# A change to a kernel

A Trainium2 kernel in Tile for eight cores. Each change is traced through the code before it is run; then its result is given, and at the end why.

## The inputs

From the reference program:

~~~python
D_MODEL = 1024
BATCH = 1
SEQ = 2048
DEPTH = 1
MIX_WIDTH = D_MODEL
GLA_WIDTH = MIX_WIDTH // 2
GMLP_WIDTH = MIX_WIDTH - GLA_WIDTH
GLA_HEADS = 4
GLA_DV = GLA_WIDTH // GLA_HEADS
GLA_DK = GLA_DV // 2
GLA_KEY_WIDTH = GLA_HEADS * GLA_DK
GLA_LOWRANK = 16
GLA_TAU = 16.0
GLA_CHUNK = 64
GMLP_GROUPS = 4
GMLP_GROUP_DIM = GMLP_WIDTH // GMLP_GROUPS
GMLP_CHUNK = 128
D_FF = int(math.ceil(8 * D_MODEL / 3 / 256) * 256)
EPS = 1e-6
PROJ_SIZES = [GLA_KEY_WIDTH, GLA_KEY_WIDTH, GLA_WIDTH, GLA_WIDTH,
              GLA_LOWRANK, GLA_LOWRANK, 2 * GMLP_WIDTH]
PROJ_WIDTH = sum(PROJ_SIZES)
PROJ_SPLITS = [int(v) for v in np.cumsum(PROJ_SIZES)[:-1]]
kernel_name = "hybrid_gla_gmlp_encoder_block"
_first_inputs = setup_float32
_narrow_inputs = setup_float32
~~~

The reference program's inputs, by name, type and shape, before any split over the cores:

~~~text
x: bfloat16 [1, 2048, 1024]
norm1_g: bfloat16 [1, 1024]
w_in: bfloat16 [1, 1024, 2592]
w_decay_f: bfloat16 [1, 16, 256]
b_decay_f: bfloat16 [1, 256]
w_decay_b: bfloat16 [1, 16, 256]
b_decay_b: bfloat16 [1, 256]
gla_norm_g: bfloat16 [1, 512]
gmlp_ln_g: bfloat16 [1, 512]
gmlp_ln_b: bfloat16 [1, 512]
w_spatial: bfloat16 [1, 4, 128, 128]
b_spatial: bfloat16 [1, 4, 128]
w_out: bfloat16 [1, 1024, 1024]
norm2_g: bfloat16 [1, 1024]
w_gate: bfloat16 [1, 1024, 2816]
w_up: bfloat16 [1, 1024, 2816]
w_down: bfloat16 [1, 2816, 1024]
final_norm_g: bfloat16 [1024]
~~~

## The kernel

This version passes the check below. Parts that the changes do not touch are left out, as marked.

~~~python
import numpy as np
import ml_dtypes
from contextlib import ExitStack
from concourse import bass, mybir
from concourse.libnrt import (
    PhysicalAddress,
    get_dma_mask_from_physical,
    logical_to_physical_core_id,
)
BF = mybir.dt.bfloat16
F32 = mybir.dt.float32
U16 = mybir.dt.uint16
ACT = mybir.ActivationFunctionType
ALU = mybir.AluOpType
ENG = mybir.EngineType
EPS = 1e-6
NW = 18
def input_shard_spec():
    return {"x": (None, ("core_a", "core_b", "hbm"), None)}
def _core_tables():
    m = np.ones((8, 2, 8, 8), np.float32)
    v = np.zeros((8, 2, 8), np.float32)
    for r in range(8):
        for j in range(8):
            v[r, 0, j] = j < r
            v[r, 1, j] = j > r
            for i in range(8):
                m[r, 0, j, i] = not j < i < r
                m[r, 1, j, i] = not r < i < j
    return np.concatenate([m.reshape(8, 128), v.reshape(8, 16)], axis=1)
def _constants():
    s = np.arange(128)[:, None]
    t = np.arange(128)[None, :]
# ... lines 34 to 38 left out
    ex = np.zeros((128, 2, 2, 8))
    cm = [(s[:, 0] <= 63) * 1.0, (s[:, 0] >= 64) * 1.0]
    for d in range(2):
        near, far = (0, 1) if d == 0 else (1, 0)
# ... lines 43 to 52 left out
def kernel(tc, ins, outs):
# ... lines 54 to 56 left out
    sy, act, dve, pe, pool = nc.sync, nc.scalar, nc.vector, nc.tensor, nc.gpsimd
# ... lines 58 to 61 left out
    with ExitStack() as es:
        es.enter_context(tc.manual_schedule(engines={ENG.PE, ENG.Activation, ENG.DVE, ENG.Pool, ENG.SP}))
        cst = es.enter_context(tc.sbuf_pool(name="cst", bufs=1))
# ... lines 65 to 68 left out
        ga = ga_cm.__enter__()
        ps = es.enter_context(tc.psum_pool(name="ps", bufs=6))
        psh = es.enter_context(tc.psum_pool(name="psh", bufs=2))
        def P(shape=(128, 512), dtype=F32, hold=False):
            pl = psh if hold else ps
            return pl.tile(list(shape), dtype, name="hold" if hold else "mm")
        xs = wk.tile([128, 2, 1024], BF, name="xs")
        warm = cst.tile([128, 512], BF, name="warm")
        dve.memset(warm[:], 0.0)
        cb = cst.tile([128, 544], BF, name="cb")
        gv_rows = cst.tile([24, 128], BF, name="gv_rows")
        wdec = cst.tile([97, 512], BF, name="wdec")
        dve.memset(wdec[:], 0.0)
        ident = cst.tile([128, 128], BF, name="ident")
# ... lines 83 to 89 left out
        w_in = ins["w_in"][0]
        def follow(ld, after):
            if after is not None:
                tc.add_manual_dep(ld.ins, after.ins.name, mybir.DependencyInfo(
                    mybir.DependencyClass.Sync, mybir.DependencyReason.DATA), reason="exchange first")
        def load_cols(w, c0, after=None):
            t = wp.tile([128, 8, 256], BF, name="w")
            follow(sy.dma_start(
                out=t[:], in_=w[:, c0 : c0 + 256].rearrange("(k p) n -> p k n", p=128)
            ), after)
            return t
        def load_wide(w, k0, c0, nk=4, nn=512, after=None):
            t = wp.tile([128, nk, nn], BF, name="w")
            follow(sy.dma_start(
                out=t[:],
                in_=w[k0 * 128 : (k0 + nk) * 128, c0 : c0 + nn].rearrange("(k p) n -> p k n", p=128),
            ), after)
            return t
        wv = []
        wlr = cst.tile([128, 8, 32], BF, name="wlr")
        for h in range(2):
            t = wp.tile([128, 4, 512], BF, name="w")
            wv.append(t)
            for k2 in range(2):
                r0 = 512 * h + 256 * k2
                sy.dma_start(out=t[:, 2 * k2 : 2 * k2 + 2, :],
                             in_=w_in[r0 : r0 + 256, 512:1024].rearrange("(k p) n -> p k n", p=128))
                if h == 0 and k2 == 0:
                    sy.dma_start(out=wlr[:], in_=w_in[:, 1536:1568].rearrange("(k p) n -> p k n", p=128))
        sy.dma_start(out=cb[:], in_=consts[:, :])
        wkk = load_cols(w_in, 256)
        wq = load_cols(w_in, 0)
        wsp = cst.tile([128, 4, 128], BF, name="wsp")
        bsp = cst.tile([128, 512], BF, name="bsp")
        lnb = cst.tile([128, 512], BF, name="lnb")
        sy.dma_start(out=wsp[:], in_=ins["w_spatial"][0].rearrange("g i j -> i g j"))
        sy.dma_start(out=lnb[:], in_=ins["gmlp_ln_b"][:, :].to_broadcast([128, 512]))
        sy.dma_start(out=bsp[:], in_=ins["b_spatial"][:, :, :].rearrange("l g i -> l (g i)").to_broadcast([128, 512]))
        pool.dma_start(out=wdec[0:16, 0:256], in_=ins["w_decay_f"][0])
        pool.dma_start(out=wdec[16:32, 256:512], in_=ins["w_decay_b"][0])
        pool.dma_start(out=wdec[96:97, 0:256], in_=ins["b_decay_f"][:, :])
        pool.dma_start(out=wdec[96:97, 256:512], in_=ins["b_decay_b"][:, :])
        ex0 = ga.tile([128, 8], U16, name="ex0")
        ev0 = ga.tile([128, 8, 8], U16, name="ev0")
        ex = ga.tile([128, 512], U16, name="ex")
        ev = ga.tile([128, 8, 512], U16, name="ev")
        cx = ExitStack()
        cc = cx.enter_context(tc.collective(replica_groups=groups, sems=2, shared_outs=[ev0[:], ev[:]]))
        pool.dma_start(out=gv_rows[8:16, :], in_=ins["norm2_g"][:, :].rearrange("l (k p) -> (l k) p", p=128))
        pool.dma_start(out=gv_rows[16:20, :], in_=ins["gla_norm_g"][:, :].rearrange("l (k p) -> (l k) p", p=128))
        pool.dma_start(out=gv_rows[20:24, :], in_=ins["gmlp_ln_g"][:, :].rearrange("l (k p) -> (l k) p", p=128))
        tab = cst.tile([128, 144], F32, name="tab")
        pool.dma_start(out=tab[:], in_=table[bass.ds(pid, 1), :].to_broadcast([128, 144]))
        wgv = [load_wide(w_in, 4 * h, 2080) for h in range(2)]
        wgu = [load_cols(w_in, 1568 + 256 * h) for h in range(2)]
        dmat = [cb[:, 0:128], cb[:, 128:256]]
        msk = cb[:, 256:512].rearrange("p (d t) -> p d t", d=2)
        excol = cb[:, 512:544].rearrange("p (n d c) -> p n d c", n=2, d=2)
        onesb = cst.tile([128, 128], BF, name="onesb")
        dve.memset(onesb[:], 1.0)
        epst = cst.tile([128, 1], F32, name="epst")
        dve.memset(epst[:], EPS)
        lnq = cst.tile([128, 1], F32, name="lnq")
        dve.memset(lnq[:], float(np.log(0.125)))
        sameb = {}
        for u in (64, 32):
            sameb[u] = cst.tile([128, u], BF, name=f"same{u}")
        same = cst.tile([128, 4, 32], F32, name="same")
        mh = cst.tile([128, 1], F32, name="mh")
        dve.memset(mh[:], -0.5)
        mark = cst.tile([1, 1], F32, name="mark")
        lrT = cst.tile([97, 256], BF, name="lrT")
        dve.memset(lrT[96:97, :], 1.0)
        def same_tokens():
            for u in (64, 32):
                dve.tensor_copy(sameb[u][:], ident[:, 0:u])
                for b in range(1, 128 // u):
                    dve.tensor_add(sameb[u][:], sameb[u][:], ident[:, b * u : (b + 1) * u])
            dve.tensor_copy(same[:], sameb[32][:].rearrange("p (o t) -> p o t", o=1).to_broadcast([128, 4, 32]))
        wps = P()
        def spin(n):
            for _ in range(n):
                pe.matmul(wps[:], warm[:, 0:128], warm[:], start=True, stop=True)
        spin(5)
        junk = wk.tile([128, 1024], BF, name="junk")
        lo, hi = slice(0, 512), slice(512, 1024)
        def sumsq_act(dst, src, cs):
            act.activation(junk[:, cs], src, ACT.Square, accum_out=dst)
        rs1 = wk.tile([128, 2], F32, name="rs1")
        dg1 = wk.tile([128, 2, 128], BF, name="dg1")
# ... lines 180 to 182 left out
        g1 = cst.tile([128, 8], F32, name="g1")
        dve.tensor_copy(g1[:], g1_ps[:])
        hT = ga.tile([128, 8, 256], BF, name="hT")
        xT = wk.tile([128, 8, 256], BF, name="xT")
        tps = {}
        for t in range(2):
            ts = slice(t * 128, (t + 1) * 128)
            for half in range(2):
                pt = tps[t, half] = P((128, 4, 128))
                for kk in range(4):
                    k = 4 * half + kk
                    pe.matmul(pt[:, kk, :], xs[:, t, k * 128 : (k + 1) * 128], ident[:], start=True, stop=True)
                if (t, half) != (0, 1):
                    ks = slice(4 * half, 4 * half + 4)
                    dve.tensor_tensor(hT[:, ks, ts], pt[:],
                                      g1[:, ks].rearrange("p (k o) -> p k o", o=1).to_broadcast([128, 4, 128]), ALU.mult)
                else:
                    for kk in range(4):
                        act.mul(hT[:, 4 + kk, ts], pt[:, kk, :], g1[:, 4 + kk : 5 + kk])
        sumsq_act(rs1[:, 1:2], xs[:, 1, :], slice(0, 1024))
        act.activation(rs1[:], rs1[:], ACT.Ln, bias=epst[:], scale=1.0 / 1024)
        act.activation(rs1[:], rs1[:], ACT.Exp, scale=-0.5)
        dve.tensor_copy(xT[:, 0:4, 0:128], tps[0, 0][:])
        for t in range(2):
            dve.tensor_scalar(dg1[:, t, :], ident[:], rs1[:, t : t + 1], None, ALU.mult)
        dve.tensor_copy(xT[:, 0:4, 128:256], tps[1, 0][:])
        for t in range(2):
            act.copy(xT[:, 4:8, t * 128 : (t + 1) * 128], tps[t, 1][:])
        for g in range(1, 3):
            act.copy(wdec[32 * g : 32 * g + 32, :], wdec[0:32, :])
        def fm(pt, w, h, src=None):
            src = hN if src is None else src
            for k in range(8):
                pe.matmul(pt[:, h, :], w[:, k, h * 128 : (h + 1) * 128], src[:, k, :],
                          start=k == 0, stop=k == 7)
        def tm(w2, t, pt, ks=range(8), src=None):
            src = hN if src is None else src
            for k in ks:
                pe.matmul(pt[:], src[:, k, t * 128 : (t + 1) * 128], w2[k // 4][:, k % 4, :],
                          start=k == 0, stop=k == 7)
            return pt
        v_ps = [P(hold=True) for _ in range(2)]
        for t in range(2):
            tm(wv, t, v_ps[t], range(2), hT)
        lr_ps = P((96, 256))
        for k in range(8):
            pe.matmul(lr_ps[32 * (k % 3) : 32 * (k % 3) + 32, :], wlr[:, k, :], hT[:, k, :], start=k < 3, stop=k >= 5)
        for t in range(2):
            tm(wv, t, v_ps[t], range(2, 4), hT)
        rr = wk.tile([128, 256], BF, name="rr")
        r_ps = P((128, 256))
        for t in range(2):
            pe.matmul(r_ps[:, t * 128 : (t + 1) * 128], onesb[:], dg1[:, t, :], start=True, stop=True)
        dve.tensor_copy(rr[:], r_ps[:])
        dve.tensor_tensor(lrT[0:96, :], lr_ps[:], rr[0:96, :], ALU.mult)
        hN = ga.tile([128, 8, 256], BF, name="hN")
        for k in range(0, 8, 4):
            dve.tensor_tensor(hN[:, k : k + 4, :], hT[:, k : k + 4, :],
                              rr[:].rearrange("p (o t) -> p o t", o=1).to_broadcast([128, 4, 256]), ALU.mult)
        rr2 = rr[:].rearrange("p (o t) -> p o t", o=1).to_broadcast([128, 2, 256])
        tm(wv, 0, v_ps[0], range(4, 8), hT)
        tm(wv, 1, v_ps[1], range(4, 6), hT)
        z_ps = []
        for n in range(2):
            zt = P()
            pe.matmul(zt[:], lrT[:, n * 128 : (n + 1) * 128], wdec[:], start=True, stop=True)
            z_ps.append(zt)
        tm(wv, 1, v_ps[1], range(6, 8), hT)
        k_ps = P((128, 2, 256))
        for h in range(2):
            fm(k_ps, wkk, h, hT)
        q_ps = P((128, 2, 256))
        fm(q_ps, wq, 0)
        wspT = cst.tile([128, 4, 128], BF, name="wspT")
        wspT_ps = P((128, 4, 128), BF)
        for g in range(4):
            pe.transpose(wspT_ps[:, g, :], wsp[:, g, :], ident[:])
        fm(q_ps, wq, 1)
        kr = ga.tile([128, 2, 256], BF, name="kr")
        qr = ga.tile([128, 2, 256], BF, name="qr")
        ab = ga.tile([128, 2, 512], F32, name="ab")
        la = ga.tile([128, 2, 512], BF, name="la")
        for n in range(2):
            act.activation(ab[:, n, :], z_ps[n][:], ACT.Abs)
        for n in range(2):
            act.activation(ab[:, n, :], ab[:, n, :], ACT.Exp, scale=-1.0)
        for n in range(2):
            act.activation(ab[:, n, :], ab[:, n, :], ACT.Ln, bias=1.0)
            dve.scalar_tensor_tensor(la[:, n, :], z_ps[n][:], 0.0, ab[:, n, :], ALU.min, ALU.subtract)
        v_sb = ga.tile([128, 2, 512], BF, name="v_sb")
        for t in range(2):
            act.mul(v_sb[:, t, :], v_ps[t][:], rs1[:, t : t + 1])
        dve.tensor_tensor(kr[:], k_ps[:], rr2, ALU.mult)
        dve.tensor_copy(wspT[:], wspT_ps[:])
        dve.tensor_copy(qr[:], q_ps[:])
        xp_ps = P((128, 4, 8))
        cum = []
        for n in range(2):
            ct = P((128, 4, 128))
            for dp in range(4):
                pe.matmul(ct[:, dp, :], la[:, n, dp * 128 : (dp + 1) * 128], dmat[dp // 2], start=True, stop=True)
            cum.append(ct)
        for dp in range(4):
            for n in range(2):
                pe.matmul(xp_ps[:, dp, 0:6], la[:, n, dp * 128 : (dp + 1) * 128], excol[:, n, dp // 2, 0:6],
                          start=n == 0, stop=n == 1)
        e1 = ga.tile([128, 2, 512], BF, name="e1")
        e2 = ga.tile([128, 2, 512], BF, name="e2")
        ea = ga.tile([128, 4, 6], F32, name="ea")
        kt = ga.tile([128, 2, 4, 128], BF, name="kt")
        qt = ga.tile([128, 2, 4, 128], BF, name="qt")
        def both_dirs(p, n):
            return p[:, :, n * 128 : (n + 1) * 128].rearrange("p (o r) t -> p o r t", o=1).to_broadcast([128, 2, 2, 128])
        def four(a):
            return a.rearrange("p (d r t) -> p d r t", d=2, r=2)
        for n in range(2):
            act.activation(e2[:, n, :], cum[n][:].rearrange("p a t -> p (a t)"), ACT.Exp, scale=-1.0 / 16)
            if n == 0:
                act.activation(ea[:], xp_ps[:, :, 0:6], ACT.Exp, scale=1.0 / 16)
                dve.tensor_copy(ex0[:].bitcast(F32), ea[:, :, 5:6].rearrange("p a o -> p (a o)"))
                inc0 = cc.remote_dma_broadcast_einops(ev0[:], ex0[:], remote_sem=cc.sems[0], repeat="R p f -> S p R f")
                cc.wait_inc(cc.sems[0], inc0, acquire=[ev0[:]])
                whg = [load_cols(w_in, 1024, after=pool.memset(mark[:], 0.0))]
        for n in range(2):
            dve.tensor_tensor(kt[:, n].rearrange("p (d r) t -> p d r t", d=2), both_dirs(kr, n),
                              four(e2[:, n, :]), ALU.mult)
        for n in range(2):
            act.activation(e1[:, n, :], cum[n][:].rearrange("p a t -> p (a t)"), ACT.Exp, bias=lnq[:],
                           scale=1.0 / 16)
        gv_ps = [P()]
        tm(wgv, 0, gv_ps[0], range(4))
        gvt = cst.tile([128, 24], F32, name="gvt")
        glah = cst.tile([128, 4], F32, name="glah")
        qg = cst.tile([128, 4, 128], F32, name="qg")
        q_g = P((128, 4, 128))
        for g in range(4):
            pe.matmul(q_g[:, g, :], lnb[:, g * 128 : (g + 1) * 128], wspT[:, g, :], start=True, stop=True)
        dve.tensor_tensor(qg[:].rearrange("p g i -> p (g i)"), q_g[:].rearrange("p g i -> p (g i)"), bsp[:], ALU.add)
        tm(wgv, 0, gv_ps[0], range(4, 8))
        kct = ga.tile([128, 2, 4, 128], BF, name="kct")
        for n in range(2):
            kp = P((128, 4, 128), BF)
            for dp in range(4):
                pe.transpose(kp[:, dp, :], kt[:, n, dp, :], ident[:])
            dve.tensor_copy(kct[:, n], kp[:])
        act.preload_act_table_set("gelu_and_others")
        vn = ga.tile([128, 2, 512], BF, name="vn")
        z = [rot.tile([128, 512], F32, name="zg") for _ in range(2)]
        ba = [rot.tile([128, 2], F32, name="ba") for _ in range(2)]
        rv = [rot.tile([128, 1], F32, name="rv") for _ in range(2)]
        def gate_stats(t):
            act.activation(z[t][:], gv_ps[t][:], ACT.Gelu)
        def gate_moments(t):
            bs = rot.tile([128, 6], F32, name="bs")
            dve.bn_stats(bs[:], z[t][:])
            dve.bn_aggr(ba[t][:], bs[:])
            pool.tensor_scalar(rv[t][:], ba[t][:, 1:2], EPS, None, ALU.add)
            pool.tensor_tensor(rv[t][:], rv[t][:], mh[:], ALU.pow)
        def gate_norm(t):
            dve.tensor_scalar(vn[:, t, :], z[t][:], ba[t][:, 0:1], rv[t][:], ALU.subtract, ALU.mult)
        for n in range(2):
            dve.tensor_tensor(qt[:, n].rearrange("p (d r) t -> p d r t", d=2), both_dirs(qr, n),
                              four(e1[:, n, :]), ALU.mult)
        gate_stats(0)
        gv_ps.append(P())
        tm(wgv, 1, gv_ps[1], range(2))
        st = []
        for n in range(2):
            s_ = P((128, 4, 128), hold=True)
            for dp in range(4):
                for hp in range(2):
                    h = 2 * (dp % 2) + hp
                    pe.matmul(s_[hp * 64 : hp * 64 + 64, dp, :], kct[:, n, dp, hp * 64 : hp * 64 + 64],
                              v_sb[:, n, h * 128 : (h + 1) * 128], start=True, stop=True)
            st.append(s_)
        tm(wgv, 1, gv_ps[1], range(2, 8))
        sx = ga.tile([128, 4, 128], BF, name="sx")
        s0 = ga.tile([128, 4, 128], F32, name="s0")
        e3 = ex[:].bitcast(BF).rearrange("p (a v) -> p a v", v=128)
        for dp in range(4):
            act.mul(s0[:, dp, :], st[0][:, dp, :], ea[:, dp, 2:3])
            dve.scalar_tensor_tensor(e3[:, dp, :], st[1][:, dp, :], ea[:, dp, 3:4], s0[:, dp, :], ALU.mult, ALU.add)
        gvt_ps = P((128, 24), BF)
        pe.transpose(gvt_ps[:], gv_rows[:], ident[0:24, 0:24])
        act.copy(gvt[:], gvt_ps[:])
        act.mul(glah[:], gvt[:, 16:20], 0.5)
        inc1 = cc.remote_dma_broadcast_einops(ev[:], ex[:], remote_sem=cc.sems[1], repeat="R p f -> S p R f")
        sent = pool.memset(mark[:], 0.0)
        qn = ga.tile([128, 4, 128], BF, name="qn")
        for dp in range(4):
            near = dp // 2
            pool.tensor_scalar(qn[:, dp, :], qt[:, near, dp, :], ea[:, dp, near : near + 1], None, ALU.mult)
        w_out = ins["w_out"][0]
        whg.append(load_cols(w_in, 1280, after=sent))
        wo = {}
        for c in (2, 3, 0, 1):
            wo[c] = load_wide(w_out, 2 * c, 0, nk=2, nn=1024, after=sent)
        evb = ev0[:].bitcast(F32)
        wt = ga.tile([128, 4, 8, 8], F32, name="wt")
        wj = ga.tile([128, 4, 8], F32, name="wj")
        dgj = ga.tile([128, 1, 8, 128], BF, name="dgj")
        for dp in range(4):
            d = dp // 2
            dve.tensor_tensor(
                wt[:, dp, :, :],
                evb[:, :, dp : dp + 1].rearrange("p i o -> p o i").to_broadcast([128, 8, 8]),
                tab[:, d * 64 : (d + 1) * 64].rearrange("p (j i) -> p j i", i=8), ALU.max)
        for w in (4, 2, 1):
            dve.tensor_tensor(wt[:, :, :, 0:w], wt[:, :, :, 0:w], wt[:, :, :, w : 2 * w], ALU.mult)
        for d in range(2):
            dve.tensor_tensor(wj[:, 2 * d : 2 * d + 2, :], wt[:, 2 * d : 2 * d + 2, :, 0],
                              tab[:, 128 + 8 * d : 136 + 8 * d].rearrange("p (o j) -> p o j", o=1).to_broadcast([128, 2, 8]),
                              ALU.mult)
        gate_stats(1)
        for t in range(2):
            gate_moments(t)
        for dp in range(4):
            act.mul(sx[:, dp, :], st[dp // 2][:, dp, :], ea[:, dp, 4:5])
        def diag_act(dp, js=range(1, 8)):
            for j in js:
                act.mul(dgj[:, 0, j, :], ident[:], wj[:, dp, j : j + 1])
        sin = ga.tile([128, 4, 128], BF, name="sin")
        tmp2 = ga.tile([128, 7, 128], BF, name="tmp2")
        def weigh_act(dp, js):
            for j in js:
                act.mul(tmp2[:, j - 1, :], ev[:, j, dp * 128 : (dp + 1) * 128].bitcast(BF), wj[:, dp, j : j + 1])
        def add_dve(dp):
            a = ga.tile([128, 3, 128], BF, name="a")
            dve.tensor_tensor(a[:], tmp2[:, 0:3, :], tmp2[:, 3:6, :], ALU.add)
            dve.tensor_tensor(a[:, 0, :], a[:, 0, :], a[:, 1, :], ALU.add)
            dve.tensor_tensor(a[:, 2, :], a[:, 2, :], tmp2[:, 6, :], ALU.add)
            dve.tensor_tensor(sin[:, dp, :], a[:, 0, :], a[:, 2, :], ALU.add)
        tmp = ga.tile([128, 7, 128], F32, name="tmp")
        def fold_pool(dp):
            pool.tensor_tensor(tmp[:], ev[:, 0:7, dp * 128 : (dp + 1) * 128].bitcast(BF),
                               wj[:, dp, 0:7].rearrange("p (j o) -> p j o", o=1).to_broadcast([128, 7, 128]), ALU.mult)
            pool.tensor_tensor(tmp[:, 0:3, :], tmp[:, 0:3, :], tmp[:, 3:6, :], ALU.add)
            for j in (1, 2):
                pool.tensor_tensor(tmp[:, 0, :], tmp[:, 0, :], tmp[:, j, :], ALU.add)
            pool.tensor_tensor(sin[:, dp, :], tmp[:, 0, :], tmp[:, 6, :], ALU.add)
        diag_act(3)
        cc.wait_inc(cc.sems[1], inc1, acquire=[ev[:]])
        cx.close()
        weigh_act(2, range(1, 4))
        for dp in range(2):
            fold_pool(dp)
        pr = {}
        for n in range(2):
            scs = [P((128, 2, 2, 128)) for _ in range(2)]
            for d in range(2):
                for r in range(2):
                    for hp in range(2):
                        pp = slice(hp * 64, hp * 64 + 64)
                        dp = 2 * d + r
                        pe.matmul(scs[hp][:, d, r, :], kt[pp, n, dp, :], qt[pp, n, dp, :], start=True, stop=True)
            for hp in range(2):
                p2 = rot.tile([128, 2, 2, 128], BF, name="p2")
                dve.tensor_tensor(p2[:], scs[hp][:],
                                  msk.rearrange("p d (o t) -> p d o t", o=1).to_broadcast([128, 2, 2, 128]), ALU.mult)
                p_ = ga.tile([128, 2, 128], BF, name=f"pr{n}{hp}")
                dve.tensor_tensor(p_[:], p2[:, 0], p2[:, 1], ALU.add)
                pr[n, hp] = p_
            if n == 0:
                gate_norm(0)
            else:
                gate_norm(1)
        uT = ga.tile([128, 4, 256], BF, name="uT")
        u_ps = [P((128, 2, 256)) for _ in range(2)]
        for h in range(2):
            for i in range(2):
                fm(u_ps[h], wgu[h], i)
        weigh_act(2, range(4, 8))
        add_dve(2)
        for h in range(2):
            act.activation(uT[:, 2 * h : 2 * h + 2, :], u_ps[h][:], ACT.Gelu)
        sg = ga.tile([128, 4, 256], BF, name="sg")
        sgh = ga.tile([128, 4, 256], BF, name="sgh")
        yT = wk.tile([128, 8, 256], BF, name="yT")
        def spatial():
            sps = [P((128, 2, 2, 128)) for _ in range(2)]
            for g in range(4):
                for t in range(2):
                    pe.matmul(sps[g // 2][:, g % 2, t, :], vn[:, t, g * 128 : (g + 1) * 128], wspT[:, g, :],
                              start=True, stop=True)
            sbs = []
            for g in range(5):
                if g < 4:
                    sb = rot.tile([128, 2, 128], BF, name="sb")
                    dve.scalar_tensor_tensor(sb[:], sps[g // 2][:, g % 2], gvt[:, 20 + g : 21 + g],
                                             qg[:, g : g + 1, :].to_broadcast([128, 2, 128]), ALU.mult, ALU.add)
                    sbs.append(sb)
                if g > 0:
                    dve.tensor_tensor(yT[:, 3 + g, :], sbs[g - 1][:].rearrange("p t i -> p (t i)"),
                                      uT[:, g - 1, :], ALU.mult)
        hg_ps = []
        for h in range(2):
            pt = P((128, 2, 256))
            for i in range(2):
                fm(pt, whg[h], i)
            if h == 0:
                spatial()
            th = rot.tile([128, 2, 256], F32, name="th")
            act.activation(th[:], pt[:], ACT.Tanh, scale=0.5)
            for r in range(2):
                gh = glah[:, 2 * h + r : 2 * h + r + 1]
                act.activation(sgh[:, 2 * h + r, :], th[:, r, :], ACT.Identity, bias=gh, scale=gh)
            hg_ps.append(pt)
        wg = ins["w_gate"][0]
        wu = ins["w_up"][0]
        wd = ins["w_down"][0]
        oT = [P((128, 2, 256), hold=True) for _ in range(2)]
        for h in range(4):
            o = oT[h % 2][:, h // 2, :]
            vs = slice(h * 128, (h + 1) * 128)
            for n in range(2):
                pe.matmul(o[:, n * 128 : (n + 1) * 128], v_sb[:, n, vs], pr[n, h % 2][:, h // 2, :],
                          start=(h < 2 and n == 0), stop=False)
        wo_ps = {}
        def wout(b, ks):
            if b not in wo_ps:
                wo_ps[b] = P((128, 2, 256))
            for ff in range(2):
                f = 2 * b + ff
                for k in ks:
                    pe.matmul(wo_ps[b][:, ff, :], wo[k // 2][:, k % 2, f * 128 : (f + 1) * 128], yT[:, k, :],
                              start=(k == 4 and ff == 0), stop=(k == 3 and ff == 1))
        y_b = (4, 5, 6, 7)
        sin_ps = P((128, 128))
        for j in range(1, 8):
            pe.matmul(sin_ps[:], dgj[:, 0, j, :], ev[:, j, 384:512].bitcast(BF), start=j == 1, stop=j == 7)
        act.copy(sin[:, 3, :], sin_ps[:])
        snf = ga.tile([128, 4, 128], BF, name="snf")
        for dp in (2, 0, 3, 1):
            far = 1 - dp // 2
            dve.scalar_tensor_tensor(snf[:, dp, :], sin_ps[:] if dp == 3 else sin[:, dp, :], ea[:, dp, far : far + 1],
                                     sx[:, dp, :], ALU.mult, ALU.add)
        dve.tensor_tensor(sg[:, 0:2, :], sgh[:, 0:2, :], hg_ps[0][:], ALU.mult)
        act.preload_act_table_set("natural_log_exp_and_others")
        dve.tensor_tensor(sg[:, 2:4, :], sgh[:, 2:4, :], pt[:], ALU.mult)
        wout(0, y_b)
        for dp, n in ((2, 1), (0, 0), (3, 1), (2, 0), (0, 1), (3, 0), (1, 0), (1, 1)):
            for hp in range(2):
                pp = slice(hp * 64, hp * 64 + 64)
                lhs, rhs = (sin, qn[pp, dp, :]) if n == dp // 2 else (snf, qt[pp, n, dp, :])
                pe.matmul(oT[hp][:, dp % 2, n * 128 : (n + 1) * 128], lhs[pp, dp, :], rhs,
                          start=False, stop=(dp, n) == (1, 1))
        wout(1, y_b)
        osq = ga.tile([128, 2, 512], BF, name="osq")
        rb = ga.tile([128, 2, 512], F32, name="rb")
        rbb = ga.tile([128, 2, 512], BF, name="rbb")
        on = ga.tile([128, 2, 512], BF, name="on")
        for i in range(2):
            act.activation(osq[:, i, :], oT[i][:].rearrange("p r t -> p (r t)"), ACT.Square)
            dve.tensor_tensor(on[:, i, :].rearrange("p (r t) -> p r t", r=2), oT[i][:], sg[:, i:4:2, :], ALU.mult)
        for i in range(2):
            sp = P()
            pe.matmul(sp[:], onesb[:], osq[:, i, :], start=True, stop=True)
            wout(2 + i, y_b)
            act.activation(rb[:, i, :], sp[:], ACT.Ln, bias=epst[:], scale=1.0 / 128)
# ... lines 542 to 544 left out
        x2T = wk.tile([128, 8, 256], BF, name="x2T")
        h2T = wk.tile([128, 8, 256], BF, name="h2T")
        xsq = xs[:].rearrange("p a (b c) -> p (a b) c", c=256)
        rr_2 = wk.tile([128, 256], F32, name="rr_2")
        def residual(b):
            fs = slice(2 * b, 2 * b + 2)
            dve.tensor_tensor(x2T[:, fs, :], wo_ps[b][:], xT[:, fs, :], ALU.add)
            for f in (2 * b, 2 * b + 1):
                dve.tensor_scalar(h2T[:, f, :], x2T[:, f, :], gvt[:, 8 + f : 9 + f], None, ALU.mult)
            act.activation(xsq[:, fs, :], x2T[:, fs, :], ACT.Square)
# ... lines 555 to 564 left out
        rcv = [fb.tile([128, 8, 1024 * u // 128], BF, name=f"rcv{i}") for i, (_, u) in enumerate(units)]
        cc = es.enter_context(
            tc.collective(replica_groups=groups, sems=len(units), shared_outs=[r_[:] for r_ in rcv])
        )
        aT = fb.tile([128, 22, 256], BF, name="aT")
        def gate_up(cg, cu, h, pt, ks=range(8)):
            for i, w in enumerate((cg, cu)):
                for k in ks:
                    pe.matmul(pt[:, i, :], w[:, k, h * 128 : (h + 1) * 128], h2T[:, k, :],
                              start=(k == 0 and i == 0), stop=(k == 7 and i == 1))
            return pt
        def swiglu(pt, m):
            sgl = rot.tile([128, 2, 256], F32, name="sgl")
            dve.tensor_tensor(sgl[:, 0, :], pt[:, 0, :], rr_2[:], ALU.mult)
            act.activation(sgl[:, 1, :], sgl[:, 0, :], ACT.Silu)
            dve.tensor_tensor(sgl[:, 1, :], sgl[:, 1, :], rr_2[:], ALU.mult)
            dve.tensor_tensor(aT[:, m, :], pt[:, 1, :], sgl[:, 1, :], ALU.mult)
# ... lines 582 to 611 left out
        for u in (64, 32):
            cw = 1024 * u // 128
            gains[u] = fb.tile([128, cw], BF, name=f"gain{u}")
# ... lines 615 to 617 left out
        act.preload_act_table_set("sqrt_and_others")
        def unit_mm(ui, ks):
            t0, u = units[ui]
            nq = 128 // u
# ... lines 622 to 636 left out
        un_ps = {}
        def early(ui):
            return 8 if units[ui][1] == 64 else 8
        for ui, (t0, u) in enumerate(units):
            nq = 128 // u
            cw = 1024 // nq
            x3 = fb.tile([128, cw], F32, name=f"x3{ui}")
            ss = fb.tile([128, 1], F32, name=f"ss{ui}")
            rs = fb.tile([128, 1], F32, name=f"rs{ui}")
# ... lines 646 to 648 left out
            if ui + 1 < len(units):
                hl = fb.tile([128, 2], BF, name=f"hl{ui}")
# ... lines 651 to 667 left out
            for arm in tc.SwitchCoreId([ENG.Pool, ENG.SP] + [], n=128):
                rank = arm.logical % 8
                if rank == 0:
                    lanes = 0
                    for r in range(1, 8):
                        sp_ = logical_to_physical_core_id(arm.logical + r, arm.node_id_4, trn_type="TRN2")
                        lanes += bin(get_dma_mask_from_physical(sp_, arm.pa.phys)).count("1")
                    cc.wait_entry_barrier(synchronizes=[rcv[ui][:]])
                    cc.wait_inc(cc.sems[ui], lanes, acquire=[rcv[ui][:]])
                    for q in range(nq):
                        eng = sy
# ... lines 679 to 686 left out
~~~

## The check

Each version is built for the chip and then run in the instruction-level simulator with its race detector on. The run must end, and the outputs must be finite and agree with the reference within bounds. A version can fail by a data race, a semaphore race, a deadlock, NaN or inf, wrong values, a read of memory that it has not written, or a refusal by the build. The simulator fills memory that was never written with NaN and refuses most reads of bytes that still belong to an earlier tile. Tile gives a tile its slot at its first write; tiles of one tag take their slots in the order in which the code first writes them, while other ready work may be reordered; a deadlock over slots is found when the kernel is built.

## Change 1, to the kernel above

~~~diff
--- before.py
+++ after.py
@@ -122,9 +122,6 @@
         wsp = cst.tile([128, 4, 128], BF, name="wsp")
         bsp = cst.tile([128, 512], BF, name="bsp")
         lnb = cst.tile([128, 512], BF, name="lnb")
-        sy.dma_start(out=wsp[:], in_=ins["w_spatial"][0].rearrange("g i j -> i g j"))
-        sy.dma_start(out=lnb[:], in_=ins["gmlp_ln_b"][:, :].to_broadcast([128, 512]))
-        sy.dma_start(out=bsp[:], in_=ins["b_spatial"][:, :, :].rearrange("l g i -> l (g i)").to_broadcast([128, 512]))
         pool.dma_start(out=wdec[0:16, 0:256], in_=ins["w_decay_f"][0])
         pool.dma_start(out=wdec[16:32, 256:512], in_=ins["w_decay_b"][0])
         pool.dma_start(out=wdec[96:97, 0:256], in_=ins["b_decay_f"][:, :])
@@ -141,7 +138,9 @@
         tab = cst.tile([128, 144], F32, name="tab")
         pool.dma_start(out=tab[:], in_=table[bass.ds(pid, 1), :].to_broadcast([128, 144]))
         wgv = [load_wide(w_in, 4 * h, 2080) for h in range(2)]
-        wgu = [load_cols(w_in, 1568 + 256 * h) for h in range(2)]
+        sy.dma_start(out=wsp[:], in_=ins["w_spatial"][0].rearrange("g i j -> i g j"))
+        sy.dma_start(out=lnb[:], in_=ins["gmlp_ln_b"][:, :].to_broadcast([128, 512]))
+        sy.dma_start(out=bsp[:], in_=ins["b_spatial"][:, :, :].rearrange("l g i -> l (g i)").to_broadcast([128, 512]))
         dmat = [cb[:, 0:128], cb[:, 128:256]]
         msk = cb[:, 256:512].rearrange("p (d t) -> p d t", d=2)
         excol = cb[:, 512:544].rearrange("p (n d c) -> p n d c", n=2, d=2)
@@ -210,9 +209,9 @@
             act.copy(xT[:, 4:8, t * 128 : (t + 1) * 128], tps[t, 1][:])
         for g in range(1, 3):
             act.copy(wdec[32 * g : 32 * g + 32, :], wdec[0:32, :])
-        def fm(pt, w, h, src=None):
+        def fm(pt, w, h, src=None, ks=range(8)):
             src = hN if src is None else src
-            for k in range(8):
+            for k in ks:
                 pe.matmul(pt[:, h, :], w[:, k, h * 128 : (h + 1) * 128], src[:, k, :],
                           start=k == 0, stop=k == 7)
         def tm(w2, t, pt, ks=range(8), src=None):
@@ -253,11 +252,6 @@
             fm(k_ps, wkk, h, hT)
         q_ps = P((128, 2, 256))
         fm(q_ps, wq, 0)
-        wspT = cst.tile([128, 4, 128], BF, name="wspT")
-        wspT_ps = P((128, 4, 128), BF)
-        for g in range(4):
-            pe.transpose(wspT_ps[:, g, :], wsp[:, g, :], ident[:])
-        fm(q_ps, wq, 1)
         kr = ga.tile([128, 2, 256], BF, name="kr")
         qr = ga.tile([128, 2, 256], BF, name="qr")
         ab = ga.tile([128, 2, 512], F32, name="ab")
@@ -269,63 +263,94 @@
         for n in range(2):
             act.activation(ab[:, n, :], ab[:, n, :], ACT.Ln, bias=1.0)
             dve.scalar_tensor_tensor(la[:, n, :], z_ps[n][:], 0.0, ab[:, n, :], ALU.min, ALU.subtract)
-        v_sb = ga.tile([128, 2, 512], BF, name="v_sb")
-        for t in range(2):
-            act.mul(v_sb[:, t, :], v_ps[t][:], rs1[:, t : t + 1])
         dve.tensor_tensor(kr[:], k_ps[:], rr2, ALU.mult)
-        dve.tensor_copy(wspT[:], wspT_ps[:])
-        dve.tensor_copy(qr[:], q_ps[:])
         xp_ps = P((128, 4, 8))
-        cum = []
-        for n in range(2):
-            ct = P((128, 4, 128))
+        cum = [P((128, 4, 128)) for _ in range(2)]
+        for n in range(2):
             for dp in range(4):
-                pe.matmul(ct[:, dp, :], la[:, n, dp * 128 : (dp + 1) * 128], dmat[dp // 2], start=True, stop=True)
-            cum.append(ct)
+                pe.matmul(cum[n][:, dp, :], la[:, n, dp * 128 : (dp + 1) * 128], dmat[dp // 2], start=True, stop=True)
+            if n == 0:
+                fm(q_ps, wq, 1, ks=range(4))
         for dp in range(4):
             for n in range(2):
                 pe.matmul(xp_ps[:, dp, 0:6], la[:, n, dp * 128 : (dp + 1) * 128], excol[:, n, dp // 2, 0:6],
                           start=n == 0, stop=n == 1)
+        fm(q_ps, wq, 1, ks=range(4, 8))
         e1 = ga.tile([128, 2, 512], BF, name="e1")
         e2 = ga.tile([128, 2, 512], BF, name="e2")
         ea = ga.tile([128, 4, 6], F32, name="ea")
         kt = ga.tile([128, 2, 4, 128], BF, name="kt")
         qt = ga.tile([128, 2, 4, 128], BF, name="qt")
+        kct = ga.tile([128, 2, 4, 128], BF, name="kct")
+        v_sb = ga.tile([128, 2, 512], BF, name="v_sb")
         def both_dirs(p, n):
             return p[:, :, n * 128 : (n + 1) * 128].rearrange("p (o r) t -> p o r t", o=1).to_broadcast([128, 2, 2, 128])
         def four(a):
             return a.rearrange("p (d r t) -> p d r t", d=2, r=2)
+        act.mul(v_sb[:, 0, :], v_ps[0][:], rs1[:, 0:1])
+        kp = [P((128, 4, 128), BF) for _ in range(2)]
         for n in range(2):
             act.activation(e2[:, n, :], cum[n][:].rearrange("p a t -> p (a t)"), ACT.Exp, scale=-1.0 / 16)
-            if n == 0:
-                act.activation(ea[:], xp_ps[:, :, 0:6], ACT.Exp, scale=1.0 / 16)
-                dve.tensor_copy(ex0[:].bitcast(F32), ea[:, :, 5:6].rearrange("p a o -> p (a o)"))
-                inc0 = cc.remote_dma_broadcast_einops(ev0[:], ex0[:], remote_sem=cc.sems[0], repeat="R p f -> S p R f")
-                cc.wait_inc(cc.sems[0], inc0, acquire=[ev0[:]])
-                whg = [load_cols(w_in, 1024, after=pool.memset(mark[:], 0.0))]
-        for n in range(2):
             dve.tensor_tensor(kt[:, n].rearrange("p (d r) t -> p d r t", d=2), both_dirs(kr, n),
                               four(e2[:, n, :]), ALU.mult)
+        act.activation(ea[:], xp_ps[:, :, 0:6], ACT.Exp, scale=1.0 / 16)
+        dve.tensor_copy(ex0[:].bitcast(F32), ea[:, :, 5:6].rearrange("p a o -> p (a o)"))
+        inc0 = cc.remote_dma_broadcast_einops(ev0[:], ex0[:], remote_sem=cc.sems[0], repeat="R p f -> S p R f")
+        cc.wait_inc(cc.sems[0], inc0, acquire=[ev0[:]])
+        sent0 = pool.memset(mark[:], 0.0)
+        wgu = [load_cols(w_in, 1568 + 256 * h, after=sent0) for h in range(2)]
+        act.mul(v_sb[:, 1, :], v_ps[1][:], rs1[:, 1:2])
         for n in range(2):
             act.activation(e1[:, n, :], cum[n][:].rearrange("p a t -> p (a t)"), ACT.Exp, bias=lnq[:],
                            scale=1.0 / 16)
+        dve.tensor_copy(qr[:], q_ps[:])
         gv_ps = [P()]
         tm(wgv, 0, gv_ps[0], range(4))
+        for n in range(2):
+            for dp in range(4):
+                pe.transpose(kp[n][:, dp, :], kt[:, n, dp, :], ident[:])
+            dve.tensor_copy(kct[:, n], kp[n][:])
+        tm(wgv, 0, gv_ps[0], range(4, 6))
+        for n in range(2):
+            dve.tensor_tensor(qt[:, n].rearrange("p (d r) t -> p d r t", d=2), both_dirs(qr, n),
+                              four(e1[:, n, :]), ALU.mult)
+        st = []
+        for n in range(2):
+            s_ = P((128, 4, 128), hold=True)
+            for dp in range(4):
+                for hp in range(2):
+                    h = 2 * (dp % 2) + hp
+                    pe.matmul(s_[hp * 64 : hp * 64 + 64, dp, :], kct[:, n, dp, hp * 64 : hp * 64 + 64],
+                              v_sb[:, n, h * 128 : (h + 1) * 128], start=True, stop=True)
+            st.append(s_)
+        tm(wgv, 0, gv_ps[0], range(6, 8))
         gvt = cst.tile([128, 24], F32, name="gvt")
         glah = cst.tile([128, 4], F32, name="glah")
         qg = cst.tile([128, 4, 128], F32, name="qg")
+        wspT = cst.tile([128, 4, 128], BF, name="wspT")
+        wspT_ps = P((128, 5, 128), BF)
+        pe.transpose(wspT_ps[:, 4, 0:24], gv_rows[:], ident[0:24, 0:24])
+        for g in range(4):
+            pe.transpose(wspT_ps[:, g, :], wsp[:, g, :], ident[:])
+        gv_ps.append(P())
+        tm(wgv, 1, gv_ps[1])
         q_g = P((128, 4, 128))
         for g in range(4):
             pe.matmul(q_g[:, g, :], lnb[:, g * 128 : (g + 1) * 128], wspT[:, g, :], start=True, stop=True)
-        dve.tensor_tensor(qg[:].rearrange("p g i -> p (g i)"), q_g[:].rearrange("p g i -> p (g i)"), bsp[:], ALU.add)
-        tm(wgv, 0, gv_ps[0], range(4, 8))
-        kct = ga.tile([128, 2, 4, 128], BF, name="kct")
-        for n in range(2):
-            kp = P((128, 4, 128), BF)
-            for dp in range(4):
-                pe.transpose(kp[:, dp, :], kt[:, n, dp, :], ident[:])
-            dve.tensor_copy(kct[:, n], kp[:])
+        sx = ga.tile([128, 4, 128], BF, name="sx")
+        s0 = ga.tile([128, 4, 128], F32, name="s0")
+        e3 = ex[:].bitcast(BF).rearrange("p (a v) -> p a v", v=128)
+        for dp in range(4):
+            act.mul(s0[:, dp, :], st[0][:, dp, :], ea[:, dp, 2:3])
+            dve.scalar_tensor_tensor(e3[:, dp, :], st[1][:, dp, :], ea[:, dp, 3:4], s0[:, dp, :], ALU.mult, ALU.add)
+        inc1 = cc.remote_dma_broadcast_einops(ev[:], ex[:], remote_sem=cc.sems[1], repeat="R p f -> S p R f")
+        sent = pool.memset(mark[:], 0.0)
         act.preload_act_table_set("gelu_and_others")
+        dve.tensor_copy(wspT[:], wspT_ps[:, 0:4, :])
+        qn = ga.tile([128, 4, 128], BF, name="qn")
+        for dp in range(4):
+            near = dp // 2
+            pool.tensor_scalar(qn[:, dp, :], qt[:, near, dp, :], ea[:, dp, near : near + 1], None, ALU.mult)
         vn = ga.tile([128, 2, 512], BF, name="vn")
         z = [rot.tile([128, 512], F32, name="zg") for _ in range(2)]
         ba = [rot.tile([128, 2], F32, name="ba") for _ in range(2)]
@@ -340,47 +365,14 @@
             pool.tensor_tensor(rv[t][:], rv[t][:], mh[:], ALU.pow)
         def gate_norm(t):
             dve.tensor_scalar(vn[:, t, :], z[t][:], ba[t][:, 0:1], rv[t][:], ALU.subtract, ALU.mult)
-        for n in range(2):
-            dve.tensor_tensor(qt[:, n].rearrange("p (d r) t -> p d r t", d=2), both_dirs(qr, n),
-                              four(e1[:, n, :]), ALU.mult)
-        gate_stats(0)
-        gv_ps.append(P())
-        tm(wgv, 1, gv_ps[1], range(2))
-        st = []
-        for n in range(2):
-            s_ = P((128, 4, 128), hold=True)
-            for dp in range(4):
-                for hp in range(2):
-                    h = 2 * (dp % 2) + hp
-                    pe.matmul(s_[hp * 64 : hp * 64 + 64, dp, :], kct[:, n, dp, hp * 64 : hp * 64 + 64],
-                              v_sb[:, n, h * 128 : (h + 1) * 128], start=True, stop=True)
-            st.append(s_)
-        tm(wgv, 1, gv_ps[1], range(2, 8))
-        sx = ga.tile([128, 4, 128], BF, name="sx")
-        s0 = ga.tile([128, 4, 128], F32, name="s0")
-        e3 = ex[:].bitcast(BF).rearrange("p (a v) -> p a v", v=128)
-        for dp in range(4):
-            act.mul(s0[:, dp, :], st[0][:, dp, :], ea[:, dp, 2:3])
-            dve.scalar_tensor_tensor(e3[:, dp, :], st[1][:, dp, :], ea[:, dp, 3:4], s0[:, dp, :], ALU.mult, ALU.add)
-        gvt_ps = P((128, 24), BF)
-        pe.transpose(gvt_ps[:], gv_rows[:], ident[0:24, 0:24])
-        act.copy(gvt[:], gvt_ps[:])
-        act.mul(glah[:], gvt[:, 16:20], 0.5)
-        inc1 = cc.remote_dma_broadcast_einops(ev[:], ex[:], remote_sem=cc.sems[1], repeat="R p f -> S p R f")
-        sent = pool.memset(mark[:], 0.0)
-        qn = ga.tile([128, 4, 128], BF, name="qn")
-        for dp in range(4):
-            near = dp // 2
-            pool.tensor_scalar(qn[:, dp, :], qt[:, near, dp, :], ea[:, dp, near : near + 1], None, ALU.mult)
         w_out = ins["w_out"][0]
-        whg.append(load_cols(w_in, 1280, after=sent))
+        whg = [load_cols(w_in, 1024 + 256 * h, after=sent) for h in range(2)]
         wo = {}
         for c in (2, 3, 0, 1):
             wo[c] = load_wide(w_out, 2 * c, 0, nk=2, nn=1024, after=sent)
         evb = ev0[:].bitcast(F32)
         wt = ga.tile([128, 4, 8, 8], F32, name="wt")
         wj = ga.tile([128, 4, 8], F32, name="wj")
-        dgj = ga.tile([128, 1, 8, 128], BF, name="dgj")
         for dp in range(4):
             d = dp // 2
             dve.tensor_tensor(
@@ -393,24 +385,25 @@
             dve.tensor_tensor(wj[:, 2 * d : 2 * d + 2, :], wt[:, 2 * d : 2 * d + 2, :, 0],
                               tab[:, 128 + 8 * d : 136 + 8 * d].rearrange("p (o j) -> p o j", o=1).to_broadcast([128, 2, 8]),
                               ALU.mult)
-        gate_stats(1)
+        for t in range(2):
+            gate_stats(t)
+        dve.tensor_tensor(qg[:].rearrange("p g i -> p (g i)"), q_g[:].rearrange("p g i -> p (g i)"), bsp[:], ALU.add)
         for t in range(2):
             gate_moments(t)
+        act.copy(gvt[:], wspT_ps[:, 4, 0:24])
+        act.mul(glah[:], gvt[:, 16:20], 0.5)
         for dp in range(4):
             act.mul(sx[:, dp, :], st[dp // 2][:, dp, :], ea[:, dp, 4:5])
-        def diag_act(dp, js=range(1, 8)):
-            for j in js:
-                act.mul(dgj[:, 0, j, :], ident[:], wj[:, dp, j : j + 1])
         sin = ga.tile([128, 4, 128], BF, name="sin")
-        tmp2 = ga.tile([128, 7, 128], BF, name="tmp2")
-        def weigh_act(dp, js):
-            for j in js:
-                act.mul(tmp2[:, j - 1, :], ev[:, j, dp * 128 : (dp + 1) * 128].bitcast(BF), wj[:, dp, j : j + 1])
+        tmp2 = ga.tile([128, 2, 7, 128], BF, name="tmp2")
+        def weigh_act(dp):
+            for j in range(1, 8):
+                act.mul(tmp2[:, dp - 2, j - 1, :], ev[:, j, dp * 128 : (dp + 1) * 128].bitcast(BF), wj[:, dp, j : j + 1])
         def add_dve(dp):
             a = ga.tile([128, 3, 128], BF, name="a")
-            dve.tensor_tensor(a[:], tmp2[:, 0:3, :], tmp2[:, 3:6, :], ALU.add)
+            dve.tensor_tensor(a[:], tmp2[:, dp - 2, 0:3, :], tmp2[:, dp - 2, 3:6, :], ALU.add)
             dve.tensor_tensor(a[:, 0, :], a[:, 0, :], a[:, 1, :], ALU.add)
-            dve.tensor_tensor(a[:, 2, :], a[:, 2, :], tmp2[:, 6, :], ALU.add)
+            dve.tensor_tensor(a[:, 2, :], a[:, 2, :], tmp2[:, dp - 2, 6, :], ALU.add)
             dve.tensor_tensor(sin[:, dp, :], a[:, 0, :], a[:, 2, :], ALU.add)
         tmp = ga.tile([128, 7, 128], F32, name="tmp")
         def fold_pool(dp):
@@ -420,10 +413,9 @@
             for j in (1, 2):
                 pool.tensor_tensor(tmp[:, 0, :], tmp[:, 0, :], tmp[:, j, :], ALU.add)
             pool.tensor_tensor(sin[:, dp, :], tmp[:, 0, :], tmp[:, 6, :], ALU.add)
-        diag_act(3)
         cc.wait_inc(cc.sems[1], inc1, acquire=[ev[:]])
         cx.close()
-        weigh_act(2, range(1, 4))
+        weigh_act(2)
         for dp in range(2):
             fold_pool(dp)
         pr = {}
@@ -451,10 +443,10 @@
         for h in range(2):
             for i in range(2):
                 fm(u_ps[h], wgu[h], i)
-        weigh_act(2, range(4, 8))
-        add_dve(2)
         for h in range(2):
             act.activation(uT[:, 2 * h : 2 * h + 2, :], u_ps[h][:], ACT.Gelu)
+        add_dve(2)
+        weigh_act(3)
         sg = ga.tile([128, 4, 256], BF, name="sg")
         sgh = ga.tile([128, 4, 256], BF, name="sgh")
         yT = wk.tile([128, 8, 256], BF, name="yT")
@@ -507,14 +499,11 @@
                     pe.matmul(wo_ps[b][:, ff, :], wo[k // 2][:, k % 2, f * 128 : (f + 1) * 128], yT[:, k, :],
                               start=(k == 4 and ff == 0), stop=(k == 3 and ff == 1))
         y_b = (4, 5, 6, 7)
-        sin_ps = P((128, 128))
-        for j in range(1, 8):
-            pe.matmul(sin_ps[:], dgj[:, 0, j, :], ev[:, j, 384:512].bitcast(BF), start=j == 1, stop=j == 7)
-        act.copy(sin[:, 3, :], sin_ps[:])
+        add_dve(3)
         snf = ga.tile([128, 4, 128], BF, name="snf")
         for dp in (2, 0, 3, 1):
             far = 1 - dp // 2
-            dve.scalar_tensor_tensor(snf[:, dp, :], sin_ps[:] if dp == 3 else sin[:, dp, :], ea[:, dp, far : far + 1],
+            dve.scalar_tensor_tensor(snf[:, dp, :], sin[:, dp, :], ea[:, dp, far : far + 1],
                                      sx[:, dp, :], ALU.mult, ALU.add)
         dve.tensor_tensor(sg[:, 0:2, :], sgh[:, 0:2, :], hg_ps[0][:], ALU.mult)
         act.preload_act_table_set("natural_log_exp_and_others")
~~~

### Trace

1. Hunks in order.
   - (a) Loads of `wsp`, `lnb` and `bsp` move behind the `wgv` loads on SP; the early `wgu` loads go.
   - (b) `fm` gains `ks`.
   - (c) The `wspT_ps` block leaves the q projection; `fm(q_ps, wq, 1)` is split into k 0–3 and 4–7 around the `cum` and `xp_ps` matmuls.
   - (d) `v_sb`, `kt`, `ea`, exchange 0, `qr`, `kct`, `qt` and `st` are reordered; `wgu` loads after `sent0`.
   - (e) `wspT_ps` grows to (128,5,128) and takes the `gv_rows` transpose, so `gvt_ps` goes; `q_g` and `qg` move.
   - (f) `s0`, `e3` and exchange 1 move before the gelu preload; both `whg` loads follow `sent`.
   - (g) `dgj`, `diag_act` and `sin_ps` go; `tmp2` becomes [128,2,7,128]; `weigh_act(3)` and `add_dve(3)` are added.

2. Hunk (a): does anything read `wsp`, `lnb` or `bsp` before the moved loads are written in the code? First readers are `pe.transpose(wspT_ps[:, g, :], wsp[:, g, :], ident[:])`, the `q_g` matmuls and the `qg` add, all later. Tile derives the waits from the accesses. Tag `w` keeps its order: wv, wkk, wq, wgv, wgu, whg, wo. The wp pool's buffer count is left out, but no tile count or order in that tag changes.

3. Can SP's in-order queue close a cycle? `wgu` waits for `sent0`, a Pool memset placed after `cc.wait_inc(cc.sems[0], inc0, ...)`. Exchange 0 needs `ex0`, from `ea`, `xp_ps`, `la`, `z_ps`. Those need wv, wlr, wkk, wq and cb, all ahead on SP, and `wdec` from Pool DMAs issued earlier. `wgu` is first read at `u_ps`, after everything exchange 0 needs. `whg` waits for `sent`, behind the start of exchange 1, whose data are `e3`; that needs neither `wgu` nor `whg`. No cycle.

4. Hunks (b) and (c): accumulation in `q_ps`. Head 0 runs k 0..7 to its stop. Head 1 runs k=0 with start, 1, 2, 3; then `cum[1]` and `xp_ps` in other tiles; then k=4..7 with start False and stop at 7. The start at head 1 clears the bits of the bank, by the Trainium skill's PSUM page, but head 0 is complete and only bits are cleared. No other matmul with start lands in that bank in between. The sum is intact.

5. PSUM slots, tag `mm`, six banks, in first-write order with names a to f, each later tile counted on the slot of the sixth before it, though it may take another that is free: z0 a, z1 b, k c, q d, cum0 e, cum1 f. `xp_ps` is created before `cum` but written after, and takes a.
   - xp needs z0 freed: Abs and the `la` op come earlier.
   - gv0 takes b: z1 is freed the same way.
   - kp0 takes c: `kr` has read k_ps.
   - kp1 is counted on d, though a comes free earlier, once `ea` has read xp: `dve.tensor_copy(qr[:], q_ps[:])` precedes both `kct` copies on DVE, and its last matmul precedes gv0 on PE.
   - `wspT_ps` is counted on e, gv1 on f: each needs `e1` on ACT, which reads only `lnq` and `cum`.
   - q_g is counted on a: `ea` has read xp.

   Creating `kp` early costs nothing, since a slot comes at first write.

6. The same count onward. scs for n=0 take b and c: gv0 is freed by `gate_stats(0)`, kp0 by `kct`. For n=1 they take d and e: `wspT_ps` is freed by the `wspT` copy and by `act.copy(gvt[:], wspT_ps[:, 4, 0:24])`, both before. u_ps take f and a: `gate_stats(1)` and the `qg` add come before. hg0 b, sps c and d, hg1 e. Without `sin_ps`, wo0 takes f, wo1 a, sp0 b, wo2 c, sp1 d, wo3 e. Their predecessors are read by the uT gelus, by `sg[:, 0:2, :]` and tanh, by the spatial ops, and for e by `sg[:, 2:4, :]`, all earlier in code. The tag `hold` goes v0, v1, st0, st1, oT: st needs both `v_sb` muls, placed before; oT needs `e3`, `s0` and `sx`, also before.

7. Does a cross-engine cycle arise around `wspT`? PE transposes, runs gv1, then waits in `q_g` for the DVE copy. DVE reaches that copy after `e3`, which needs `s0` on ACT and `st` on PE; `st` precedes the transposes on PE. ACT runs v_sb0, e2, ea, v_sb1, e1, s0, then the gelus. DVE then does wt and wj, waiting for exchange 0, and only afterwards `qg`, whose `q_g` depends on the earlier DVE copy. The order is acyclic.

8. Is the wider `wspT_ps` legal? 5·128·2 = 1280 bytes, within 2048. The `gv_rows` transpose writes 24 elements from byte 1024, an even run on a 4-byte boundary, which the PSUM page requires for element-exact 2-byte transposes. Such a transpose overwrites and clears bits, never data elsewhere. DVE reads columns 0:4 and ACT reads column 4 of one bank: a read against a read collides on the chip if simultaneous. Both are accesses to one tile, and Tile serialises same-bank accesses of two engines within a tensor, so the later `gvt` copy waits for the DVE copy. Columns 24–127 of block 4 are unwritten, and both reads avoid them.

9. Who writes each moved read? `v_sb` is created before its muls and both halves precede `st`. `kt` reads `kr` and `e2`, written before; `qt` reads `qr` and `e1`, written before; `qn` follows `qt` and `ea`. `gvt` and `glah` are written before spatial and the Identity ops. `wgu`, `whg` and `sent` are bound before use. The second `mark` memset sits on Pool after the first, with the exchange steps between.

10. Activation tables: `s0` is a multiply, not a Gelu, so running it ahead of the gelu preload is harmless. The last Exp, `e1`, precedes the preload. `weigh_act(3)` consists of multiplies between Gelu and Tanh.

11. Hunk (g), indices. `weigh_act(2)` writes `tmp2[:, 0, 0]` for j=1, `[0,3]` for j=4, `[0,6]` for j=7; `weigh_act(3)` does the same in row 1. `add_dve` reads blocks 0:3, 3:6 and 6, giving t0+t3, t1+t4, t2+t5+t6: seven terms once each. For dp 2 and 3 the mask is `v[r, 1, j] = j > r`, so j=0 has weight zero and its omission is exact, as in the removed `range(1, 8)` sum. Row 1 cannot overwrite row 0 while DVE still reads it.

12. Does `a`, written a second time, block? Its first life begins and ends on DVE before the second `add_dve`, so even one buffer suffices. `sin[:, 3, :]` is written by `add_dve(3)` before `snf` and the oT matmuls. Rounding is bf16 per add, as already for dp 2; the former path also rounded its weights and stored `sin` in bf16. That is far from a changed formula.

13. Exchange 1: `weigh_act(3)` reads `ev` after `cc.wait_inc(cc.sems[1], inc1, acquire=[ev[:]])`, and nothing later writes `ev`. ACT waiting there with `weigh_act(2)` cannot delay this core's send, since `s0` and `e3` precede it. Each semaphore keeps one broadcast and one wait.

14. Space: `dgj` frees 2048 bytes per partition and `tmp2` adds 1792, so `ga` shrinks by 256 bytes. Removed names `dgj`, `diag_act` and `sin_ps` have no remaining printed use; the left-out lines cannot be tested.

15. Weighing: no fault was met. The riskiest new access is the two-engine read of `wspT_ps`, closed by the `gvt` copy being a tracked access to the same tile, ahead of the slot's reuse. Next is the slot counted from `q_ps` to kp1, closed by `dve.tensor_copy(qr[:], q_ps[:])` standing before the `kct` copies. The forecast is that the version runs to the end with values inside the bounds.

Verdict before the run: it passes the check (chance of passing: 88 in 100).

### Result

The version read memory that it had not written, or went out of bounds.

~~~text
concourse.bass_interp.WorkerFailure: Worker process crashed during simulation: 1 (exit code 1), 2 (exit code 1), 3 (exit code 1), 4 (exit code 1), 5 (exit code 1), 6 (exit code 1), 7 (exit code 1), 8 (exit code 1)
Worker 1 raised RuntimeError: Attempt to read data for sbuf tensor wspT_415 (id: 60) accessed memory that's uninitialized
(The other workers' errors are in this exception's `raised`, and on stderr.)
~~~

## Trying a fix

The message says that SBUF tensor `wspT` was read before anything had written it. Its only printed writer is `dve.tensor_copy(wspT[:], wspT_ps[:, 0:4, :])`. Before the change that copy stood ahead of the `q_g` matmuls. The change puts it behind them, after `e3` and exchange 1. Tile derives waits from accesses in code order, so a matmul placed first gets no wait for the later copy; the copy instead waits for the matmul. Step 7 assumed the opposite wait. A repair has to put the copy before the four matmuls in the code. Moving the copy up would make DVE wait for the `wspT_ps` transposes ahead of `e3`; moving the matmuls down keeps both engines' instruction order. The printed moved reads of `qr`, `kct`, `v_sb`, `gvt` and `qg` show no such slip.

~~~diff
--- before.py
+++ after.py
@@ -335,7 +335,4 @@
         gv_ps.append(P())
         tm(wgv, 1, gv_ps[1])
-        q_g = P((128, 4, 128))
-        for g in range(4):
-            pe.matmul(q_g[:, g, :], lnb[:, g * 128 : (g + 1) * 128], wspT[:, g, :], start=True, stop=True)
         sx = ga.tile([128, 4, 128], BF, name="sx")
         s0 = ga.tile([128, 4, 128], F32, name="s0")
@@ -348,4 +345,7 @@
         act.preload_act_table_set("gelu_and_others")
         dve.tensor_copy(wspT[:], wspT_ps[:, 0:4, :])
+        q_g = P((128, 4, 128))
+        for g in range(4):
+            pe.matmul(q_g[:, g, :], lnb[:, g * 128 : (g + 1) * 128], wspT[:, g, :], start=True, stop=True)
         qn = ga.tile([128, 4, 128], BF, name="qn")
         for dp in range(4):
~~~

The four matmuls now read `wspT` after its write, so Tile makes PE wait for the DVE copy. That copy needs only the transposes and `e3`, whose `st` matmuls precede `q_g` on PE, so no cycle arises. No PE instruction lies between the old and new places: the first-write order of tag `mm` and all space totals stay. `qg` still follows. The remaining risk is a later fault that the crash hid, perhaps in left-out lines. Chance of passing: 88 in 100.

The patched version passed the check.

The run confirms that the printed order was the fault and that no second fault lay behind it for this check; the patched version was not run on a chip. The patch cures the fault: the matmuls now wait for the copy, which the data require. It gives up nothing of the change, but PE's score matmuls, queued behind `q_g`, now also stand behind DVE's `e3` work. The printed code shows no other place to mend.

## Why change 1 failed

The deciding rule is Tile's dependency tracking in trace order: a read depends only on writes already traced. Before the change the `wspT` copy was traced above the `q_g` loop, and that alone gave the matmuls their wait. The result on a chip would be wrong too: by program order the matmuls would multiply by whatever bytes lay in the slot, and `qg` would carry that product into `sb` and `yT`.

The trace in hindsight. Step 7 went wrong: "PE transposes, runs gv1, then waits in `q_g` for the DVE copy." and "whose `q_g` depends on the earlier DVE copy". The copy is earlier than the `qg` add on DVE, but it is not earlier in the code than the `q_g` matmuls. It was assumed that data flow fixes the order, while the diff prints the `q_g` loop ahead of the copy, with `s0`, `e3`, exchange 1 and the gelu preload between. The patched version makes the step's sentence true.

Step 9 set out to ask who writes each moved read, but never listed `wspT`. Step 2 covered the new order of `wsp`, not of the transposed tile. Step 15 then chose the wrong riskiest access, and its clean verdict falls with step 7. The slot recount in steps 5 and 6 does not bear on this fault.

To carry over. When a change moves a tile's writer or any of its readers, check for each reader that the writes it needs stand above it in the traced code, since a read gets no wait on a write traced after it.
